# A change to a kernel

A Trainium2 kernel in raw Bass. Each change is traced through the code before it is run; then its result is given, and at the end why.

## The inputs

From the reference program:

~~~python
D_MODEL = 1024
BATCH = 1
SEQ = 1024
DEPTH = 2
A_HEADS = 4
A_HEAD_DIM = 64
A_WIDTH = A_HEADS * 2 * A_HEAD_DIM
Q_BLOCK = 128
B_WIDTH = 512
B_GROUPS = 4
B_GROUP_DIM = B_WIDTH // B_GROUPS
B_CHUNK = 128
C_HEADS = 8
C_HEAD_DIM = 64
C_WIDTH = C_HEADS * C_HEAD_DIM
C_PATTERNS = ((128, 1), (512, 4), (2048, 16))
C_BLOCK = 128
N_BRANCH = 3
BRANCH_WIDTH = 512
IN_COLS = 4 * A_WIDTH + 3 * B_WIDTH + 4 * C_WIDTH + N_BRANCH * D_MODEL
ROPE_THETA = 500000.0
ROPE_FRAC = 4
EPS = 1e-6
N_META = 16
D_MIX = 1024
FOURIER_HEADS = 4
FOURIER_HEAD_DIM = 64
D_FOURIER = FOURIER_HEADS * FOURIER_HEAD_DIM
POOL_WINDOWS = (2, 4, 8, 16)
N_POOL_GROUPS = 4
POOL_GROUP_DIM = 64
D_POOL = N_POOL_GROUPS * POOL_GROUP_DIM
MLA_HEADS = 4
QK_NOPE_DIM = 128
QK_ROPE_DIM = 64
V_HEAD_DIM = 128
D_ATTN = MLA_HEADS * V_HEAD_DIM
Q_LORA_RANK = 384
KV_LORA_RANK = 256
ROPE_THETA_2 = 10000.0
QUERY_BLOCK = 128
NORM_EPS = 1e-6
_drawn_inputs = setup_inputs
def setup_inputs(seed=0):
    out = dict(first_inputs(seed))
    for name, value in second_inputs(seed + 1).items():
        if name != "x":
            out[name + "_2"] = value
    return out
def setup_inputs(seed=0):
    import zlib
    import numpy as np
    out = dict(_drawn_inputs(seed))
    spreads = {}
    factors = {'lam_q1': 2.75,
     'lam_k1': 3.082,
     'lam_q2': 3.207,
     'subln_g': 4.276,
     'sgu_ln_g': 7.336,
     'sgu_ln_b': 8.0,
     'norm_w_2': 4.424,
     'pool_scale_2': 8.0,
     'q_norm_w_2': 8.0,
     'kv_norm_w_2': 8.0,
     'final_norm_w_2': 2.832}
    for name, (base, spread) in spreads.items():
        noise = np.random.default_rng([zlib.crc32(name.encode()), seed]).standard_normal(out[name].shape)
        drawn = base * np.exp(spread * noise) if base else spread * noise
        out[name] = __import__('jax').numpy.asarray(drawn.astype(out[name].dtype))
    for name, factor in factors.items():
        out[name] = (out[name] * factor).astype(out[name].dtype)
    return out
~~~

## The kernel

This version passes the check below. Parts that the changes do not touch are left out, as marked.

~~~python
import math
from contextlib import ExitStack
import numpy as np
import concourse.bass as bass
from concourse import mybir
F32 = mybir.dt.float32
F32R = mybir.dt.float32r
I32 = mybir.dt.int32
ALU = mybir.AluOpType
ACT = mybir.ActivationFunctionType
AX = mybir.AxisListType
P = 128
D = 1024
S = 1024
# ... lines 15 to 36 left out
TC1 = [(0, 512), (512, 512)]
# ... lines 38 to 47 left out
class Engine:
# ... lines 49 to 51 left out
    def wait(self, *marks):
        for m in marks:
            if isinstance(m, list):
                self.wait(*m)
            elif m is not None:
                self.queue.append((m, None, 0))
        return self
    def do(self, fn, sem=None, step=1):
        sem = sem or self.name
        self.counts[sem] = self.counts.get(sem, 0) + step
        self.queue.append((sem, fn, step))
        return (sem, self.counts[sem])
# ... lines 64 to 67 left out
    def replay(self, eng, sems):
        waited = {}
        for at, fn, step in self.queue:
            if fn is None:
# ... lines 72 to 74 left out
            else:
                fn(eng).then_inc(sems[at], step)
class Shared:
    pass
def state(nc, t, order, stop):
    env = Shared()
    env.counts = {}
    env.pe, env.act, env.dve, env.pool, env.sp = (Engine(n, env.counts) for n in ENGINES)
    env.engine = {"dve": env.dve, "pool": env.pool}
    env.nc, env.t, env.order, env.stop = nc, t, order, stop
    env.used = []
    env.loaded = 0
    env.weights_split, env.weights_used, env.stage_split = {}, {}, {}
    env.bank = 0
    env.bank_emptied = [None, None]
    env.pt_emptied = None
    env.po_emptied = None
    env.fillers = []
    env.offset = {}
    env.gate_stored = {}
    alloc(env)
    return env
def at(env, name, off, shape, dt=F32):
# ... lines 98 to 100 left out
    env.offset[name] = end
    return env.nc.alloc_sbuf_tensor_at(name, list(shape), dt, offset=off)
def alloc(env):
# ... lines 104 to 106 left out
    env.h0 = o
    env.H = (at(env, "Hhi", o, [P, 8, S], F32R), at(env, "Hlo", o + 32768, [P, 8, S], F32R))
    env.ob = at(env, "ob", o + 65536, [P, P])
    o += 66560
    env.y0 = o
    env.Y = (at(env, "Yhi", o, [P, 4, L2], F32R), at(env, "Ylo", o + 16640, [P, 4, L2], F32R))
    env.X = at(env, "X", o, [P, 8, L2])
    o += 33280
    env.stage = [at(env, f"stage{i}", o + 4096 * i, [P, 1024]) for i in range(NS)]
    o += 4096 * NS
    env.W = []
# ... lines 118 to 120 left out
    env.ident = at(env, "ident", o, [P, P])
    o += 512
    env.ones = at(env, "ones", o, [P, P])
    o += 512
    env.vec = at(env, "vec", o, [P, 128])
    o += 512
    env.st = at(env, "st", o, [P, 192])
    o += 768
    env.free0 = o
    env.pj = [nc.alloc_psum_tensor(f"pj{i}", (P, 512), F32) for i in range(2)]
    env.pS = nc.alloc_psum_tensor("pS", (P, 2048), F32)
    env.pt = nc.alloc_psum_tensor("pt", (P, 512), F32)
    env.po = nc.alloc_psum_tensor("po", (P, 512), F32)
def load(env, c):
    assert c < NR or c - NR in env.weights_used
# ... lines 136 to 140 left out
    th = env.pool.wait(got, env.weights_used.get(c - NR)).do(lambda e: e.tensor_scalar(hi, stage, 1.0, 0.0, ALU.mult, ALU.add))
    tl = env.pool.wait(th).do(lambda e: e.tensor_tensor(lo, stage, hi.bitcast(F32), ALU.subtract))
    env.stage_split[c] = tl
    env.weights_split[c] = tl
def weights(env, key):
    i = len(env.used)
    env.used.append(key)
    if env.order is not None:
        assert env.order[i] == key
        while env.loaded <= min(i + NR - 1, len(env.order) - 1):
            load(env, env.loaded)
            env.loaded += 1
    return i, env.W[i % NR], env.weights_split.get(i)
def passes(env, ps, w, r, ks, first=True, last=True):
    todo = []
    for wa, ra in ks:
        todo += [(wa(w[0]), ra(r[0])), (wa(w[0]), ra(r[1])), (wa(w[1]), ra(r[0]))]
    def fn(e):
        for i, (a, b) in enumerate(todo):
            m = e.matmul(ps, a, b, start=first and i == 0, stop=last and i == len(todo) - 1)
        return m
    return fn
def unit(env, w, koff, K, r, t0, n, *waits):
    b = env.bank
    env.bank = 1 - b
    ks = [(lambda x, k=k: x[:, koff + k * P:koff + k * P + P], lambda x, k=k: x[:, k, t0:t0 + n])
          for k in range(K)]
    ps = env.pj[b][:, 0:n]
    tok = env.pe.wait(env.bank_emptied[b], *waits).do(passes(env, ps, w, r, ks))
    return b, ps, tok
def chunk(env, key, tcs, evac, koff=0, K=8, r=None, rtok=None):
    box = {}
    def one(i):
        if i == 0:
            box["w"] = weights(env, key)
        ci, w, wt = box["w"]
        t0, n = tcs[i]
        toks = rtok if rtok is not None else env.h_ready
        b, ps, tok = unit(env, w, koff, K, r or env.H, t0, n, wt, toks[i])
        if i == len(tcs) - 1:
            env.weights_used[ci] = tok
        env.bank_emptied[b] = evac(ps, tok, i, t0, n)
    return [lambda i=i: one(i) for i in range(len(tcs))]
# ... lines 184 to 186 left out
def fill(env, n=1):
    for _ in range(n):
        if env.fillers:
            env.fillers.pop(0)()
def split(env, src, hi, lo, *waits, eng="dve", scale=None):
    th = env.act.wait(*waits).do(lambda e: e.activation(hi, src, ACT.Copy, scale=1.0 if scale is None else scale))
# ... lines 193 to 196 left out
def rstd(env, acc, acctok, tiles, count, diag, RS, *waits):
# ... lines 198 to 201 left out
    def sums(e):
        for i, (t0, n) in enumerate(tiles):
            m = e.matmul(env.po[0:n, i:i + 1], acc[:, t0:t0 + n], env.ones[:, 0:1], start=True, stop=True)
        return m
    ts = env.pe.wait(acctok, env.po_emptied, env.const, *waits).do(sums)
# ... lines 207 to 212 left out
    env.po_emptied = tv
    tp = [env.pool.wait(tv, env.const).do(lambda e, a=a, b=b: e.tensor_tensor(
# ... lines 215 to 217 left out
    for i, (t0, n) in enumerate(tiles):
        td.append(env.dve.wait(tp, *waits).do(lambda e, i=i, n=n: e.tensor_scalar(
            diag[0:n, i, 0:n], env.ident[0:n, 0:n], st[0:n, 16 + i:17 + i], None, ALU.mult)))
    env.diag_built = td[-1]
# ... lines 222 to 224 left out
    for b, tl in enumerate(banks):
        ps = env.pj[env.bank]
        bi = env.bank
        env.bank = 1 - bi
        def bc(e, i=i, tl=tl, ps=ps):
            o = 0
            for j, (t0, n) in enumerate(tl):
# ... lines 232 to 234 left out
        tok = env.pe.wait(td[i:i + len(tl)], env.bank_emptied[bi]).do(bc)
        t0 = tl[0][0]
        n = sum(x for _, x in tl)
        tc = env.act.wait(tok, *waits).do(lambda e, ps=ps, t0=t0, n=n: e.activation(RS[:, t0:t0 + n], ps[:, 0:n], ACT.Copy))
        env.bank_emptied[bi] = tc
# ... lines 240 to 242 left out
def normalise(env, X, x_ready, RS, rtok, tcs, gain, tmps, *waits):
    rel = [None] * len(tmps)
    env.h_ready = []
    n_ = 0
    for t0, n in tcs:
        toks = []
        for k in range(8):
            i = n_ % len(tmps)
            n_ += 1
            tmp = tmps[i][:, 0:n]
            a = env.dve.wait(x_ready, rtok, rel[i], *waits).do(lambda e, k=k, tmp=tmp, t0=t0, n=n: e.scalar_tensor_tensor(
                out=tmp, in0=X[:, k, t0:t0 + n], scalar=gain(k), in1=RS[:, t0:t0 + n],
                op0=ALU.mult, op1=ALU.mult))
            rel[i] = split(env, tmp, env.H[0][:, k, t0:t0 + n], env.H[1][:, k, t0:t0 + n], a, *waits,
                                eng="pool" if k % 3 == 2 else "dve")
            toks.append(rel[i])
        env.h_ready.append(toks)
def alloc1(env):
    o = env.free0
    env.cos = at(env, "cos", o, [P, S]); o += 4096
    env.sin = at(env, "sin", o, [P, S]); o += 4096
    env.mask = {"a": at(env, "mA", o, [P, S]), "c": at(env, "mC", o + 4096, [P, S])}; o += 8192
    env.s1 = o
    env.qk = {n: (at(env, f"{n}hi", o + 8192 * i, [P, S], F32R), at(env, f"{n}lo", o + 8192 * i + 4096, [P, S], F32R))
               for i, n in enumerate("qk")}
    o += 16384
    env.V = [at(env, f"V{i}", o + 4096 * i, [P, 8, P]) for i in range(2)]; o += 8192
    env.Z = at(env, "Z", o, [P, S]); o += 4096
    env.tmp = [at(env, f"tmp{i}", o + 2048 * i, [P, 512]) for i in range(4)]; o += 8192
    env.Pm = [[at(env, f"P{i}{m}", o + 8192 * i + 4096 * m, [P, S]) for m in range(2)] for i in range(2)]
    o += 16384
    env.PT = [at(env, f"PT{m}", o + 4096 * m, [P, 8, P]) for m in range(2)]; o += 8192
    o = env.s1
    env.U = at(env, "U", o, [P, 4, S]); o += 16384
    env.VT = at(env, "VT", o, [P, 4, S]); o += 16384
    env.bt = [at(env, f"bt{i}", o + 2048 * i, [P, 512]) for i in range(6)]; o += 12288
    env.vb = (at(env, "vbhi", o, [P, 512], F32R), at(env, "vblo", o + 2048, [P, 512], F32R)); o += 4096
    env.wc = (at(env, "wchi", o, [P, 4, P], F32R), at(env, "wclo", o + 2048, [P, 4, P], F32R)); o += 4096
    env.brow = [at(env, f"brow{i}", o + 2048 * i, [P, 512]) for i in range(3)]; o += 6144
    o = env.s1
    env.RS = at(env, "RS1", o, [P, S])
    env.diag = at(env, "diag1", o + 4096, [P, 8, P])
    env.ntmp = [at(env, f"ntmp1{i}", o + 8192 + 2048 * i, [P, 512]) for i in range(4)]
    env.TH = [at(env, f"TH{i}", o + 4096 * i, [P, S]) for i in range(4)]; o += 16384
    env.Mb = [at(env, f"Mb{i}", o + 4096 * i, [P, S]) for i in range(2)]; o += 8192
    env.mt = [at(env, f"mt{i}", o + 2048 * i, [P, 512]) for i in range(2)]; o += 4096
    env.xr = [at(env, f"xr{i}", o + 4096 * i, [P, S]) for i in range(2)]; o += 8192
    env.acc = at(env, "acc1", o, [P, S]); o += 4096
    env.sq = [at(env, f"sq1{i}", o + 2048 * i, [P, 512]) for i in range(2)]; o += 4096
    o = env.s1
    env.posi = at(env, "posi", o, [P, S], I32)
    env.ang = [at(env, f"ang{i}", o + 4096 * (i + 1), [P, S]) for i in range(5)]
    env.lam = at(env, "lam", o + 24576, [P, DEPTH, 4, 64])
    env.lamt = at(env, "lamt", o + 24576 + 2048, [P, 64])
def phase(env):
    env.ph = [e.now() for e in (env.pe, env.act, env.dve, env.pool) if e.queue]
    return env.ph
def prologue(env):
    t = env.t
    env.diag_built = None
    env.ph = None
    c = [env.sp.dma("c0", env.ident[:, :], t["c_ident"]), env.sp.dma("c0", env.vec[:, :], t["c_vec"])]
    o1 = env.dve.do(lambda e: e.memset(env.ones[:, :], 1.0))
    env.const = [c[-1], o1]
def tables(env):
# ... lines 308 to 312 left out
    x = env.dve.wait(d, env.const).do(lambda e: e.tensor_copy(posf[:, :], env.posi[:, :]))
# ... lines 314 to 348 left out
    for l in range(DEPTH):
        lt.append(env.dve.wait(env.const).do(lambda e, l=l: e.tensor_scalar(
            vec[:, 48 + l:49 + l], vec[:, 50 + l:51 + l], 0.5 * (1.0 - LAM_INIT[l]), None, ALU.mult)))
    env.nlam = [st[:, 64 + 4 * l + 3:64 + 4 * l + 4] for l in range(DEPTH)]
    env.tabtok = [tabs, lt]
def loadmasks(env):
    env.masktok = [env.sp.wait(env.ph).dma("c3", env.mask["a"][:, :], env.t["c_masks"][0, :, :]),
                    env.sp.wait(env.ph).dma("c3", env.mask["c"][:, :], env.t["c_masks"][1, :, :])][-1]
def first_x(env):
    d = None
    toks = []
    for k in range(8):
        toks.append(env.sp.dma(f"x{k}", env.X[:, k, 0:S], env.t["xT"][k, :, :]))
    squares(env, toks, 0, TC1)
    env.x_ready = toks
def square(env, k, i, t0, n, xo, tok):
    src = env.X[:, k, xo + t0:xo + t0 + n]
    if k == 0:
        env.acctok[i] = env.act.wait(tok, env.ph).do(lambda e: e.activation(env.acc[:, t0:t0 + n], src, ACT.Square))
        return
    s = env.sqn % 2
    env.sqn += 1
    a = env.act.wait(tok, env.sq_added[s], env.ph).do(lambda e: e.activation(env.sq[s][:, 0:n], src, ACT.Square))
    env.acctok[i] = env.dve.wait(a, env.acctok[i]).do(lambda e: e.tensor_tensor(
        env.acc[:, t0:t0 + n], env.acc[:, t0:t0 + n], env.sq[s][:, 0:n], ALU.add))
    env.sq_added[s] = env.acctok[i]
def squares(env, toks, xo, tcs):
    env.acctok = {}
    env.sq_added = [None, None]
    env.sqn = 0
    for k in range(8):
        for i, (t0, n) in enumerate(tcs):
            square(env, k, i, t0, n, xo, toks[k])
def norm1(env, l):
    ph = phase(env)
    rt = rstd(env, env.acc, list(env.acctok.values()), [(i * P, P) for i in range(8)], D, env.diag, env.RS, ph)
    normalise(env, env.X, env.x_ready, env.RS, rt, TC1, lambda k: env.vec[:, 32 + 8 * l + k:33 + 8 * l + k],
                   env.ntmp, ph)
    phase(env)
def evac_qk(env, name, scale, rel):
    hi, lo = env.qk[name]
    sw, t1 = env.tmp[0], env.tmp[1]
    mask = [(i + 8) % 16 if i < 16 else i for i in range(32)]
    def evac(ps, tok, i, t0, n):
        a = env.dve.wait(tok, env.tmp_read[0], env.ph).do(lambda e: e.stream_shuffle(sw[:, :], ps, mask))
        b = env.dve.wait(tok, env.tmp_read[1], env.tabtok, env.ph).do(lambda e: e.scalar_tensor_tensor(
            out=t1[:, :], in0=ps, scalar=scale, in1=env.cos[:, t0:t0 + n], op0=ALU.mult, op1=ALU.mult))
        c = env.pool.wait(a, env.tabtok).do(lambda e: e.tensor_tensor(sw[:, :], sw[:, :], env.sin[:, t0:t0 + n], ALU.mult))
        d = env.dve.wait(b, c).do(lambda e: e.scalar_tensor_tensor(
            out=t1[:, :], in0=sw[:, :], scalar=scale, in1=t1[:, :], op0=ALU.mult, op1=ALU.add))
        env.tmp_read[0] = d
# ... lines 400 to 430 stand in the diff
    for d in range(8):
        env.gate_stored[d] = [None, None]
        def evac(ps, tok, i, t0, w, d=d):
            a = env.act.wait(tok, env.tmp_read[2], env.ph).do(lambda e: e.activation(th[:, :], ps, ACT.Tanh, scale=0.5))
            env.tmp_read[2] = env.gate_stored[d][i] = env.sp.wait(a).dma(
                "gs", env.t["gates"][l, n // 2, d, :, t0:t0 + w], th[:, :])
            return a
        units += chunk(env, ("in1", l, COL["gl"] + n * D + d * P), TC1, evac)
    return units
def evac_z(env, rel):
    th = env.tmp[2]
    def evac(ps, tok, i, t0, n):
        a = env.act.wait(tok, env.tmp_read[2], env.ph).do(lambda e: e.activation(th[:, :], ps, ACT.Tanh, scale=0.5))
        b = env.dve.wait(a, rel, env.ph).do(lambda e: e.scalar_tensor_tensor(
            out=env.Z[:, t0:t0 + n], in0=th[:, :], scalar=1.0, in1=ps, op0=ALU.add, op1=ALU.mult))
        env.tmp_read[2] = env.ztok[i] = b
        return b
    return evac
def attention(env, l, br):
    diff = br == "a"
    st, po, pt = env.st, env.po, env.pt
    env.tmp_read = [None] * 4
    env.qktok = {"q": [None] * 2, "k": [None] * 2}
    env.vtok = [[None] * 2 for _ in range(2)]
    env.ztok = [None] * 2
    env.ytok = [[], []]
    qk_used = None
    v_used = [None, None]
    z_used = [None]
    s_read = [None, None]
    turned = {}
    def pt_index(s, m):
        return s % 2 if diff else m
    def pt_of(s, m):
        return env.PT[pt_index(s, m)]
    p_used = [[None, None], [None, None]]
    pt_used = [None, None]
    mask = env.mask[br]
    key = lambda n, j: ("in1", l, COL[br + n] + j * P)
    def qk_units(j, rel):
        return (chunk(env, key("q", j), TC1, evac_qk(env, "q", -SCALE1, lambda: rel))
                + chunk(env, key("k", j), TC1, evac_qk(env, "k", 1.0, lambda: rel)))
    def v_units(j):
        return value_units(env, key("v", j), j % 2, v_used[j % 2])
    run(env, qk_units(0, None))
    run(env, v_units(0))
# ... lines 477 to 479 left out
    def scores(s):
# ... lines 481 to 484 left out
        toks = []
        for m in range(2):
            r = slice(64 * m, 64 * m + 64)
            def fn(e, r=r, m=m, nk=nk, qb=qb):
                for c0 in range(0, nk, 512):
                    n = min(512, nk - c0)
                    out = env.pS[:, 1024 * m + c0:1024 * m + c0 + n]
                    for i, (a, b) in enumerate(((0, 0), (0, 1), (1, 0))):
                        x = e.matmul(out, qhi[a][r, qb * P:qb * P + P], khi[b][r, c0:c0 + n],
                                     start=i == 0, stop=i == 2)
                return x
            toks.append(env.pe.wait(s_read[m], env.qktok["q"][qb // 4], env.qktok["k"][0], env.qktok["k"][1] if qb >= 4 else None).do(fn))
# ... lines 497 to 529 left out
    def turns(s):
# ... lines 531 to 533 left out
        for m, tok in enumerate(ready[s]):
            dst = pt_of(s, m)
            for f in range(0, nb, 4):
                c = min(4, nb - f)
                if f == 0:
                    bank, emptied = pt, env.pt_emptied
                else:
                    b = env.bank
                    env.bank = 1 - b
                    bank, emptied = env.pj[b], env.bank_emptied[b]
                def tr(e, m=m, f=f, c=c, bank=bank):
                    for i in range(c):
                        x = e.transpose(bank[:, i * P:i * P + P], env.Pm[s % 2][m][:, (f + i) * P:(f + i) * P + P],
                                        env.ident[:, :])
                    return x
                a = env.pe.wait(tok, emptied, env.const).do(tr)
                src = bank[:, 0:c * P].rearrange("p (a b) -> p a b", a=c)
                if diff or m == 0:
                    x = env.act.wait(a, pt_used[pt_index(s, m)], env.ph).do(
                        lambda e, src=src, f=f, c=c, dst=dst: e.activation(dst[:, f:f + c, :], src, ACT.Copy))
# ... lines 554 to 556 left out
                if f == 0:
                    env.pt_emptied = x
                else:
                    env.bank_emptied[b] = x
                turned[s].append(x)
            p_used[s % 2][m] = a
    def values(s):
        j, qb = steps[s]
        nb = qb + 1
        v = env.V[j % 2]
# ... lines 567 to 572 left out
            return x
        x = env.pe.wait(turned[s], env.vtok[j % 2][0], env.vtok[j % 2][1] if nb > 4 else None, env.po_emptied).do(pv)
        for m in range(1 if diff else 2):
            pt_used[pt_index(s, m)] = x
        v_used[j % 2] = x
        return x
    ob_turned = [None]
    def normal(s, pvt):
        b = stat(s)
        ob = env.ob
        if diff:
            x = env.act.wait(pvt, ob_turned[0], env.ph).do(lambda e: e.activation(
                ob[:, :], po[:, 0:P], ACT.Square, scale=st[:, b + 4:b + 5], accum_out=st[:, b + 7:b + 8]))
            x = env.dve.wait(x).do(lambda e: e.tensor_scalar(st[:, b + 8:b + 9], st[:, b + 7:b + 8], 1.0 / P, EPS,
                                                             ALU.mult, ALU.add))
            x = env.pool.wait(x, env.const).do(lambda e: e.tensor_tensor(st[:, b + 9:b + 10], st[:, b + 8:b + 9],
                                                                         env.vec[:, 0:1], ALU.pow))
            x = env.pool.wait(x).do(lambda e: e.tensor_tensor(st[:, b + 10:b + 11], st[:, b + 9:b + 10],
                                                              st[:, b + 4:b + 5], ALU.mult))
            return env.act.wait(x).do(lambda e: e.activation(ob[:, :], po[:, 0:P], ACT.Copy, scale=st[:, b + 10:b + 11]))
        for m in range(2):
            x = env.act.wait(pvt, ready[s][m], ob_turned[0], env.ph).do(lambda e, m=m: e.activation(
                ob[:, 64 * m:64 * m + 64], po[:, 64 * m:64 * m + 64], ACT.Copy, scale=st[:, b + 4 + m:b + 5 + m]))
        return x
    def finish(s, normed):
        j, qb = steps[s]
        x = ob_turned[0] = env.pe.wait(normed).do(lambda e: e.transpose(po[:, 256:384], env.ob[:, :], env.ident[:, :]))
        yt = env.tmp[3]
        c = (qb % 4) * P
        gain = env.vec[:, 48 + l:49 + l] if diff else 0.5
        x = env.dve.wait(x, env.ztok[qb // 4], env.tmp_read[3], env.ph).do(lambda e: e.scalar_tensor_tensor(
            out=yt[:, c:c + P], in0=po[:, 256:384], scalar=gain, in1=env.Z[:, qb * P:qb * P + P],
            op0=ALU.mult, op1=ALU.mult))
        env.po_emptied = x
        if qb % 4 == 3:
            h = qb // 4
            env.tmp_read[3] = split(env, yt[:, :], env.Y[0][:, j, 512 * h:512 * h + 512],
                                    env.Y[1][:, j, 512 * h:512 * h + 512], x, env.y_free)
            env.ytok[h].append(env.tmp_read[3])
        if qb == 7:
            z_used[0] = x
    scores(0)
    soft(0)
    ready[0] = combine(0)
    gates = gate_units(env, l, 0 if diff else 2)
# ... lines 618 to 627 stand in the diff
        if qb < 7:
            soft(s + 1)
        if normed:
            finish(s - 1, normed)
        if qb == 6 and j < 3:
            env.fillers = qk_units(j + 1, qktok[s + 1]) + env.fillers
            fill(env, 4)
        fill(env, 1)
        pvt = values(s)
        if qb < 7:
            ready[s + 1] = combine(s + 1)
        normed = normal(s, pvt)
        if qb == 7 and s + 1 < len(steps):
            scores(s + 1)
            soft(s + 1)
            ready[s + 1] = combine(s + 1)
            fill(env, 99)
    finish(s, normed)
    fill(env, 99)
def mixing(env, l):
    t, st, bt, po, pt = env.t, env.st, env.bt, env.po, env.pt
    ph = env.ph
    rows = [env.sp.wait(ph).dma("c4", env.brow[i][:, :], t["brows"][l, i:i + 1, :].to_broadcast([P, 512])) for i in range(3)][-1]
    d = env.sp.wait(ph).dma("c5", bt[4][:, :], t["sguT"][l, :, :])
    a = env.pool.wait(d).do(lambda e: e.affine_select(
        out=bt[4][:, :].rearrange("p (g t) -> p g t", g=4), in_=bt[4][:, :].rearrange("p (g t) -> p g t", g=4),
        compare_op=ALU.is_ge, fill=0.0, base=0, pattern=[[0, 4], [1, P]], channel_multiplier=-1))
    weights_split = split(env, bt[4][:, :].rearrange("p (g t) -> p g t", g=4), env.wc[0][:, :, :], env.wc[1][:, :, :], a, ph)
    bt_used = [None] * 6
    gn = [0]
    key = lambda n, j: ("in1", l, COL["b" + n] + j * P)
    vtok = [[None] * 2 for _ in range(4)]
    utok = [[None] * 2 for _ in range(4)]
    def gelu(dst, toks, j):
        def evac(ps, tok, i, t0, n):
            g = gn[0] % 2
            gn[0] += 1
            a, b = bt[2 * g], bt[2 * g + 1]
            x = env.act.wait(tok, bt_used[2 * g], ph).do(lambda e: e.activation(a[:, :], ps, ACT.Square))
            x = env.dve.wait(x).do(lambda e: e.tensor_scalar(a[:, :], a[:, :], GELU_A, 1.0, ALU.mult, ALU.add))
            x = env.dve.wait(x, bt_used[2 * g + 1], ph).do(lambda e: e.tensor_tensor(b[:, :], a[:, :], ps, ALU.mult))
            bt_used[2 * g] = x
            x = env.act.wait(x).do(lambda e: e.activation(b[:, :], b[:, :], ACT.Tanh, scale=GELU_C))
            x = env.dve.wait(x, ph).do(lambda e: e.scalar_tensor_tensor(
                out=dst[:, j, t0:t0 + n], in0=b[:, :], scalar=1.0, in1=ps, op0=ALU.add, op1=ALU.mult))
            bt_used[2 * g + 1] = toks[j][i] = x
            return x
        return evac
    def gate(j):
        def evac(ps, tok, i, t0, n):
            g = gn[0] % 2
            gn[0] += 1
            a = bt[2 * g]
            x = env.act.wait(tok, bt_used[2 * g], ph).do(lambda e: e.activation(a[:, :], ps, ACT.Tanh, scale=0.5))
            x = rel = env.dve.wait(x).do(lambda e: e.scalar_tensor_tensor(
                out=a[:, :], in0=a[:, :], scalar=1.0, in1=ps, op0=ALU.add, op1=ALU.mult))
            x = env.pool.wait(x, utok[j][i]).do(lambda e: e.tensor_tensor(
                env.U[:, j, t0:t0 + n], env.U[:, j, t0:t0 + n], a[:, :], ALU.mult))
            bt_used[2 * g] = utok[j][i] = x
            return rel
        return evac
    for j in range(4):
        run(env, chunk(env, key("v", j), TC1, gelu(env.VT, vtok, j)))
    for j in range(4):
        env.fillers += chunk(env, key("u", j), TC1, gelu(env.U, utok, j))
        env.fillers += chunk(env, key("z", j), TC1, gate(j))
# ... lines 694 to 696 left out
    for n in range(8):
        c = slice(n * P, n * P + P)
        def tr(e, c=c):
            for g in range(4):
                x = e.transpose(pt[:, g * P:g * P + P], env.VT[:, g, c], env.ident[:, :])
            return x
        a = env.pe.wait([v[n // 4] for v in vtok], env.pt_emptied, env.const).do(tr)
        b = 96 + 16 * (n % 4)
        x = env.dve.wait(a, ph).do(lambda e, b=b: e.bn_stats(st[:, b:b + 6], pt[:, :]))
# ... lines 706 to 708 left out
        x = env.pool.wait(x, env.const).do(lambda e, b=b: e.tensor_tensor(st[:, b + 9:b + 10], st[:, b + 8:b + 9],
                                                           env.vec[:, 0:1], ALU.pow))
        w = bt[4 + n % 2]
        x = env.dve.wait(x, lrel, bt_used[4 + n % 2], ph).do(lambda e, b=b, w=w: e.tensor_scalar(w[:, :], pt[:, :], st[:, b + 6:b + 7],
                                                               st[:, b + 9:b + 10], ALU.subtract, ALU.mult))
        env.pt_emptied = x
# ... lines 715 to 720 left out
        def mix(e):
            for g in range(4):
                for i, (p, q) in enumerate(((0, 0), (0, 1), (1, 0))):
# ... lines 724 to 730 left out
        env.po_emptied = x
        mtok[n // 4].append(x)
    fill(env, 99)
    env.ytok = [[], []]
    for i, (t0, n) in enumerate(TC1):
# ... lines 736 to 743 left out
def merge(env, l, n, first, final):
    ph = phase(env)
# ... lines 746 to 749 left out
    h_ready = [[], []]
    box = {}
    thtok = {}
    for d in range(8):
        TH, mb = env.TH[d % 4], env.Mb[d % 2]
        if first and d % 2 == 0:
            for g in (d, d + 1):
                thtok[g] = [None, None]
                def evac(ps, tok, i, t0, w, g=g):
                    thtok[g][i] = env.act.wait(tok, th_used[g % 4], ph).do(
                        lambda e: e.activation(env.TH[g % 4][:, t0:t0 + w], ps, ACT.Tanh, scale=0.5))
                    return thtok[g][i]
                run(env, chunk(env, ("in1", l, COL["gl"] + n * D + g * P), TC1, evac))
        if not first:
            ld = env.sp.wait(mb_stored[d % 2], env.mtok[d], ph).dma(f"m{d % 2}", mb[:, :], env.t["merged"][d, :, :])
            thtok[d] = [env.sp.wait(env.gate_stored[d], th_used[d % 4], ph).dma(
                f"gl{d % 4}", TH[:, :], env.t["gates"][l, n // 2, d, :, :])] * 2
        parts = []
        used = []
        for i, (t0, w) in enumerate(TC1):
            if d % 2 == 0 and i == 0:
                box["w"] = weights(env, ("wb", l, n, d // 2))
            ci, wt, wtok = box["w"]
            b, ps, tok = unit(env, wt, 512 * (d % 2), 4, env.Y, t0, w, wtok, env.ytok[i])
            env.weights_used[ci] = tok
            if first:
# ... lines 776 to 778 left out
                env.bank_emptied[b] = x
            else:
# ... lines 781 to 784 left out
                env.bank_emptied[b] = x
# ... lines 786 to 789 left out
            if not first:
                x = y
                if final:
                    x = split(env, mb[:, t0:t0 + w], env.H[0][:, d, t0:t0 + w], env.H[1][:, d, t0:t0 + w],
                              x, ph2, scale=0.5)
                    h_ready[i].append(x)
# ... lines 796 to 801 left out
    env.y_free = env.pe.now()
    phase(env)
    env.ph = env.ph + [x for x in mb_stored if x is not None]
    if final:
        env.h_ready = h_ready
def output1(env, l):
    ph = phase(env)
    xo = META if l == DEPTH - 1 else 0
    env.acctok, env.sq_added, env.sqn = {}, [None, None], 0
    ring_added = [[], []]
    env.x_ready = []
    env.restok = []
    src = env.t["xT"] if l == 0 else env.t["xres"]
    for e_ in range(8):
        ring = env.xr[e_ % 2]
        ld = env.sp.wait(ring_added[e_ % 2], env.resready[e_], ph).dma(f"r{e_ % 2}", ring[:, :], src[e_, :, :])
        toks = []
        def evac(ps, tok, i, t0, n, e_=e_, ring=ring, ld=ld, toks=toks):
            x = env.dve.wait(tok, ld, ph).do(lambda e: e.tensor_tensor(env.X[:, e_, xo + t0:xo + t0 + n], ps, ring[:, t0:t0 + n],
                                                         ALU.add))
            square(env, e_, i, t0, n, xo, x)
            toks.append(x)
            return x
        run(env, chunk(env, ("out1", l, e_), TC1, evac))
# ... lines 826 to 829 left out
    env.resready = env.restok
# ... lines 831 to 834 left out
    env.resready = [None] * 8
    env.y_free = None
    for l in range(DEPTH):
        norm1(env, l)
        env.mb_stored = [None, None]
        env.mtok = [None] * 8
        env.y_free = env.ph + list(env.restok) if l else env.ph
# ... lines 842 to 855 left out
def alloc2(env):
    h = env.h0
    env.H = (at(env, "H2hi", h, [P, 8, L2], F32R), at(env, "H2lo", h + 33280, [P, 8, L2], F32R))
    env.YA = (at(env, "YAhi", h, [P, 4, L2], F32R), at(env, "YAlo", h + 16640, [P, 4, L2], F32R))
    o = h + 33280
    env.qn = (at(env, "qnhi", o, [P, L2], F32R), at(env, "qnlo", o + 4160, [P, L2], F32R)); o += 8320
    env.qr = (at(env, "qrhi", o, [P, L2], F32R), at(env, "qrlo", o + 4160, [P, L2], F32R)); o += 8320
    env.kn = (at(env, "knhi", o, [P, L2], F32R), at(env, "knlo", o + 4160, [P, L2], F32R)); o += 8320
    v0 = at(env, "V20", o, [P, 9, P]); o += 4608
    env.yt2 = at(env, "yt2", o, [P, 352]); o += 1408
    env.rt = [at(env, f"rt{i}", o + 1056 * i, [P, 260]) for i in range(2)]
    o = env.free0
    env.cos2 = at(env, "cos2", o, [P, L2]); o += 4160
    env.sin2 = at(env, "sin2", o, [P, L2]); o += 4160
    env.s2 = o
    env.X2 = at(env, "X2", o, [P, 8, L2]); o += 33280
    env.xr2 = [at(env, f"xr2{i}", o + 4160 * i, [P, L2]) for i in range(2)]; o += 8320
    env.acc2 = at(env, "acc2", o, [P, L2]); o += 4160
    env.sq2 = [at(env, f"sq2{i}", o + 1056 * i, [P, 260]) for i in range(2)]; o += 2112
    env.RS2 = at(env, "RS2", o, [P, L2]); o += 4160
    env.diag2 = at(env, "diag2", o, [P, 9, 116]); o += 4192
    env.nt2 = [at(env, f"nt2{i}", o + 1056 * i, [P, 260]) for i in range(6)]; o += 6336
    o = env.s2
    env.fe = (at(env, "fehi", o, [P, 2, 2, LP], F32R), at(env, "felo", o + 10240, [P, 2, 2, LP], F32R))
    env.Fy = at(env, "Fy", o, [P, 2, L2])
    env.z = (at(env, "zhi", o + 8320, [P, L2], F32R), at(env, "zlo", o + 12480, [P, L2], F32R)); o += 20480
    env.A = (at(env, "Ahi", o, [P, 5, 512], F32R), at(env, "Alo", o + 10240, [P, 5, 512], F32R))
# ... lines 883 to 910 left out
def squares2(env, X, toks):
    env.acctok, env.sq_added, env.sqn = {}, [None, None], 0
    for k in range(8):
        for i, (t0, n) in enumerate(TC2):
# ... lines 915 to 926 left out
def between(env):
# ... lines 928 to 937 left out
    if env.stop == "first":
# ... lines 939 to 954 left out
def fourier_pool(env, l):
# ... lines 956 to 978 left out
    def evac_f(i):
        def evac(ps, tok, c, t0, n):
            x = env.act.wait(tok, ph).do(lambda e: e.activation(env.Fx[i][:, t0:t0 + n], ps, ACT.Copy))
            ftok[i].append(x)
            return x
        return evac
    for i in range(2):
        run(env, chunk(env, key("f", i), TC2, evac_f(i)))
    ptok = [[], []]
    def evac_p(i):
        def evac(ps, tok, c, t0, n):
            x = env.act.wait(tok, ph).do(lambda e: e.activation(env.PX[i][:, 8 + t0:8 + t0 + n], ps, ACT.Copy))
            ptok[i].append(x)
            return x
        return evac
    fetok = []
    m = HALF - 1
    for i in range(2):
        F = env.Fx[i]
        buf = env.A0[i]
        rel = None
        for part, op in ((0, ALU.add), (1, ALU.subtract)):
            w = buf[:, part, 0:m]
# ... lines 1002 to 1006 left out
    for i in range(2):
        run(env, chunk(env, key("p", i), TC2, evac_p(i)))
    atok = []
    for lt in range(5):
        def amm(e, lt=lt):
            for part in range(2):
                for i in range(2):
                    out = po[:, part * 256 + i * P:part * 256 + i * P + P]
                    for q, (a, b) in enumerate(((0, 0), (0, 1), (1, 0))):
# ... lines 1016 to 1043 left out
    z_used = [None]
    ztok = {}
    def zsplit(i, parts, S_by_row):
        toks = []
        for r, S_ in S_by_row:
            toks.append(split(env, S_[r, 8:1048], env.z[0][r, :], env.z[1][r, :], parts, z_used, atok))
# ... lines 1050 to 1055 left out
    for kc, (k0, n) in enumerate(KC):
        eo = [None] * 4
        for part in range(2):
            for piece, lts in enumerate(((0, 1, 2), (3, 4))):
                ci, w, wt = weights(env, ("dft", part, kc, piece))
                def dmm(e, part=part, lts=lts, w=w, n=n):
                    for i in range(2):
                        bank = 2 * part + i
                        out = env.pS[:, 512 * bank:512 * bank + n]
                        for lt in lts:
                            c = (lt - lts[0]) * n
                            for q, (p, r) in enumerate(((0, 0), (0, 1), (1, 0))):
# ... lines 1068 to 1070 left out
                tok = env.pe.wait(wt, atok, ps_read[2 * part:2 * part + 2], env.stage_split2).do(dmm)
                env.weights_used[ci] = tok
            eo[2 * part] = eo[2 * part + 1] = tok
        for i in range(2):
            E, O = env.pS[:, 512 * i:512 * i + n], env.pS[:, 1024 + 512 * i:1024 + 512 * i + n]
            ob = env.osb[i]
            x = env.act.wait(eo[2 + i], osb_read[i], ph).do(lambda e, ob=ob, O=O, n=n: e.activation(ob[:, 0:n], O, ACT.Copy))
# ... lines 1078 to 1102 left out
    def evac_fg(i):
        def evac(ps, tok, c, t0, n):
            g, w, rel = silu2(ps, tok)
            x = env.pool.wait(rel, fytok[i]).do(lambda e: e.tensor_tensor(w[:, :], w[:, :], env.Fy[:, i, t0:t0 + n], ALU.mult))
            gt_used[g] = split(env, w[:, :], env.Y[0][:, i, t0:t0 + n], env.Y[1][:, i, t0:t0 + n], x, env.y_free,
                                  scale=0.5)
            env.y2tok[c].append(gt_used[g])
            return rel
        return evac
    for i in range(2):
        run(env, chunk(env, key("fg", i), TC2, evac_fg(i)))
# ... lines 1114 to 1121 left out
    def pool_out(i, zs):
        for c, (t0, n) in enumerate(TC2):
            bi = env.bank
            env.bank = 1 - bi
            ps = env.pj[bi][:, 0:n]
            def pm(e, t0=t0, n=n, ps=ps):
                for q, (p, r) in enumerate(((0, 0), (0, 1), (1, 0))):
                    x = e.matmul(ps, env.pw[p][:, i, :], env.z[r][:, t0:t0 + n], start=q == 0, stop=q == 2)
                return x
            tok = env.pe.wait(zs, pwtok, env.bank_emptied[bi]).do(pm)
            z_used[0] = tok
# ... lines 1133 to 1138 left out
            env.bank_emptied[bi] = x
# ... lines 1140 to 1143 left out
    run(env, chunk(env, key("pg", 0), TC2, evac_pg))
# ... lines 1145 to 1151 left out
    run(env, chunk(env, key("pg", 1), TC2, evac_pg))
    pool_out(1, zs1)
    phase(env)
def latent(env, l):
# ... lines 1156 to 1161 left out
    def evac_c(buf, k, toks, acc, atoks):
        def evac(ps, tok, c, t0, n):
            x = env.act.wait(tok, ph).do(lambda e: e.activation(buf[:, k, t0:t0 + n], ps, ACT.Copy))
            toks[k].append(x)
            if k == 0:
                y = env.act.wait(tok, atoks["rel"], ph).do(lambda e: e.activation(acc[:, t0:t0 + n], ps, ACT.Square))
                atoks[c] = y
                return y
            g = n_[0] % 6
            n_[0] += 1
            y = env.act.wait(tok, qt_used[g], ph).do(lambda e: e.activation(qt[g][:, :], ps, ACT.Square))
            z = env.dve.wait(y, atoks[c]).do(lambda e: e.tensor_tensor(acc[:, t0:t0 + n], acc[:, t0:t0 + n], qt[g][:, :], ALU.add))
            atoks[c] = qt_used[g] = z
            return y
        return evac
    def normed(buf, parts, K, toks, atoks, gain):
        rt = rstd(env, env.accq, [atoks[c] for c in range(4)], KT, P * K, env.dgq, env.RSq, atoks["use"])
        out = []
        for t0, n in TC2:
            row = []
            for k in range(K):
                g = n_[0] % 6
                n_[0] += 1
                x = env.dve.wait(rt, toks[k], qt_used[g]).do(lambda e, g=g, k=k, t0=t0, n=n: e.scalar_tensor_tensor(
                    out=qt[g][:, :], in0=buf[:, k, t0:t0 + n], scalar=env.vec[:, gain + k:gain + k + 1],
# ... lines 1187 to 1192 left out
    aq = {"rel": None, "use": ph}
    for k in range(3):
        run(env, chunk(env, key("cq", k), TC2, evac_c(env.CQ, k, cq, env.accq, aq)))
    env.qntok = normed(env.CQ, env.QN, 3, cq, aq, 76 + 3 * l)
    ck = [[] for _ in range(2)]
    ak = {"rel": env.qntok + [env.pe.now()], "use": [env.qntok]}
# ... lines 1199 to 1201 left out
    for k in range(2):
        run(env, chunk(env, key("ckv", k), TC2, evac_c(env.CK, k, ck, env.accq, ak)))
    env.kntok = normed(env.CK, env.KN, 2, ck, ak, 82 + 2 * l)
    qt_used[0] = qt_used[1] = env.kntok
    run(env, chunk(env, ("kr2", l), TC2, kr))
    gtoks = []
    rel2 = [[qt_used[2 + i], env.kntok] for i in range(4)]
    for j in range(4):
        def evac(ps, tok, c, t0, n, j=j):
            w = qt[2 + c]
            x = env.act.wait(tok, rel2[c], ph).do(lambda e: e.activation(w[:, :], ps, ACT.Tanh, scale=0.5))
            y = env.dve.wait(x).do(lambda e: e.scalar_tensor_tensor(out=w[:, :], in0=w[:, :], scalar=1.0, in1=ps,
                                                                op0=ALU.add, op1=ALU.mult))
            rel2[c] = env.sp.wait(y).dma(f"g{c}", env.t["agate"][j, :, t0:t0 + n], w[:, :])
            return y
        run(env, chunk(env, key("ag", j), TC2, evac))
# ... lines 1218 to 1220 left out
def evac_rope(env, parts, scale, toks, rel, sw, t1, relbox):
    def evac(ps, tok, c, t0, n):
        for i, j in ((0, 32), (32, 0), (64, 96), (96, 64)):
            x = env.act.wait(tok, relbox[0], env.ph).do(lambda e, i=i, j=j: e.activation(sw[i:i + 32, 0:n], ps[j:j + 32, :], ACT.Copy))
        b = env.dve.wait(tok, x, relbox[1], env.tab2, env.ph).do(lambda e: e.scalar_tensor_tensor(
            out=t1[:, 0:n], in0=ps, scalar=scale, in1=env.cos2[:, t0:t0 + n], op0=ALU.mult, op1=ALU.mult))
        y = env.pool.wait(x, env.tab2).do(lambda e: e.tensor_tensor(sw[:, 0:n], sw[:, 0:n], env.sin2[:, t0:t0 + n], ALU.mult))
        d = env.dve.wait(b, y).do(lambda e: e.scalar_tensor_tensor(
            out=t1[:, 0:n], in0=sw[:, 0:n], scalar=scale, in1=t1[:, 0:n], op0=ALU.mult, op1=ALU.add))
        relbox[0] = d
        relbox[1] = toks[c] = split(env, t1[:, 0:n], parts[0][:, t0:t0 + n], parts[1][:, t0:t0 + n], d, rel())
        return b
    return evac
def attention2(env, l):
    st, po, pt = env.st, env.po, env.pt
# ... lines 1236 to 1240 left out
    vtok = [[None] * 9, [None] * 9]
# ... lines 1242 to 1248 left out
    def part(dst, toks, scale, rel):
        def evac(ps, tok, c, t0, n):
            toks[c] = split(env, ps, dst[0][:, t0:t0 + n], dst[1][:, t0:t0 + n], tok, rel, ph, scale=scale)
            return toks[c]
        return evac
    def rope_units(h, rel):
        return chunk(env, ("uq", l, 4 + h // 2), TC2, evac_rope(env, env.qr, -SCALE2, rtok, lambda: [rel, ph],
                                                                    env.rt[0], env.rt[1], rb),
                          K=3, r=env.QN, rtok=env.qntok)
    def q_units(h, rel):
        return chunk(env, ("uq", l, h), TC2, part(env.qn, qtok, -SCALE2, rel), K=3, r=env.QN, rtok=env.qntok)
    vt = env.P2
    def kv_units(h, rel):
        return chunk(env, ("uk", l, h), TC2, part(env.kn, ktok, None, rel), K=2, r=env.KN, rtok=env.kntok)
    def v_units(h):
        box = {}
        toks = vtok[h % 2]
        rel = v_used[h % 2]
        def one(j):
            if j == 0:
                box["w"] = weights(env, ("uv", l, h))
            ci, w, wt = box["w"]
            tiles = KT[3 * j:3 * j + 3]
            bi = env.bank
            env.bank = 1 - bi
            ps = env.pj[bi]
            def fn(e):
                for i, (t0, n) in enumerate(tiles):
                    q = 0
                    for k in range(2):
                        for a, b in ((0, 0), (1, 0), (0, 1)):
                            x = e.matmul(ps[0:n, i * P:i * P + P], env.KN[a][:, k, t0:t0 + n],
                                         w[b][:, k * P:k * P + P], start=q == 0, stop=q == 5)
                            q += 1
                return x
            tok = env.pe.wait(wt, env.kntok, env.bank_emptied[bi]).do(fn)
            if j == 2:
                env.weights_used[ci] = tok
            x = None
            full = [n for _, n in tiles]
            if full[-1] == full[0]:
                groups = [(0, 3, 116)]
            else:
                groups = [(0, 2, 116), (2, 1, full[-1])]
            xs = []
            for g0, gn, n in groups:
                xs.append(env.act.wait(tok, rel, ph).do(lambda e, g0=g0, gn=gn, n=n: e.activation(
                    env.V2[h % 2][0:n, 3 * j + g0:3 * j + g0 + gn, :],
                    ps[0:n, g0 * P:(g0 + gn) * P].rearrange("p (a b) -> p a b", a=gn), ACT.Copy)))
            for i in range(3):
                toks[3 * j + i] = xs
            env.bank_emptied[bi] = xs
        return [lambda j=j: one(j) for j in range(3)]
# ... lines 1302 to 1304 left out
    run(env, v_units(0))
# ... lines 1306 to 1309 left out
    def scores(s):
# ... lines 1311 to 1313 left out
        def fn(e):
            for c, (t0, n) in enumerate(TC2):
                out = env.pS[0:nq, 512 * c:512 * c + n]
                i = 0
                for A, B, rr in ((env.qn, env.kn, slice(0, P)), (env.qr, env.KR, r)):
                    for a, b in ((0, 0), (0, 1), (1, 0)):
                        x = e.matmul(out, A[a][rr, q0:q0 + nq], B[b][rr, t0:t0 + n], start=i == 0, stop=i == 5)
                        i += 1
            return x
        qk[s] = env.pe.wait(env.stage_split2, qtok, ktok, rtok, env.krtok).do(fn)
# ... lines 1324 to 1336 left out
    def values(s):
# ... lines 1338 to 1340 left out
        for f in range(0, 9, 4):
            tl = KT[f:f + 4]
            def tr(e, f=f, tl=tl):
                for i, (t0, n) in enumerate(tl):
                    x = e.transpose(pt[0:n, i * 116:i * 116 + nq], env.P2[s % 2][0:nq, t0:t0 + n],
                                    env.ident[0:nq, 0:nq])
                return x
            a = env.pe.wait(ex[s][0], env.pt_emptied).do(tr)
# ... lines 1349 to 1351 left out
            src = pt[0:n, 0:c * 116].rearrange("p (a b) -> p a b", a=c)[:, :, 0:nq]
            if f == 4:
                x = env.act.wait(a, pt_used, ph).do(lambda e, dst=dst, src=src: e.activation(dst, src, ACT.Copy))
            else:
                x = env.dve.wait(a, pt_used, ph).do(lambda e, dst=dst, src=src: e.tensor_copy(dst, src))
            env.pt_emptied = x
            ev.append(x)
        p_used[s % 2] = a
        def pv(e):
            for i, (t0, n) in enumerate(KT):
                x = e.matmul(po[0:nq, 0:P], env.PT2[0:n, i, 0:nq], env.V2[h % 2][0:n, i, :], start=i == 0, stop=i == 8)
            return x
        pt_used[0] = v_used[h % 2] = p = env.pe.wait(ev, vtok[h % 2], env.po_emptied).do(pv)
        return p
    def finish(s, p):
# ... lines 1367 to 1375 left out
        x = env.act.wait(p, ex[s], ob_turned, ph).do(lambda e: e.activation(ob[0:nq, :], po[0:nq, 0:P], ACT.Copy, scale=st[0:nq, b + 2:b + 3]))
        ob_turned[0] = x = env.pe.wait(x).do(lambda e: e.transpose(po[:, 256:256 + nq], ob[0:nq, :], env.ident[0:nq, 0:nq]))
# ... lines 1378 to 1387 left out
    for s, (h, q) in enumerate(steps):
        if q == 0 and h < 3:
            env.fillers += v_units(h + 1)
        if s + 1 < len(steps):
# ... lines 1392 to 1395 left out
            if q == 7 and h < 3:
                rel = qk[s + 1]
                if h == 1:
                    env.fillers += rope_units(2, rel)
                env.fillers += q_units(h + 1, rel) + kv_units(h + 1, rel)
# ... lines 1401 to 1404 left out
def output2(env, l):
# ... lines 1406 to 1412 left out
    for e_ in range(8):
# ... lines 1414 to 1416 left out
        def evac(ps, tok, i, t0, n, e_=e_, ring=ring, ld=ld, toks=toks):
            x = env.dve.wait(tok, ld, ph).do(lambda e: e.tensor_tensor(env.X2[:, e_, t0:t0 + n], ps, ring[:, t0:t0 + n], ALU.add))
            square2(env, env.X2, e_, i, t0, n, x)
            toks.append(x)
            return x
        run(env, chunk(env, ("out2", l, e_), TC2, evac, r=R, rtok=ytok))
# ... lines 1423 to 1428 left out
def second_block(env):
# ... lines 1430 to 1444 left out
    for k in range(8):
        for i, (t0, n) in enumerate(TC2):
# ... lines 1447 to 1450 left out
def build(env):
# ... lines 1452 to 1455 left out
    if env.stop == "first":
# ... lines 1457 to 1495 left out
def constants():
# ... lines 1497 to 1503 left out
    rel = q - (np.arange(S)[None, :] - 896)
    masks = np.zeros((2, P, S), np.float32)
    masks[0] = np.where(rel >= 0, 0.0, BIG)
    w = (rel >= 0) * ((rel <= 128) * 1 + ((rel % 4 == 0) & (rel <= 512)) * 1 + (rel % 16 == 0) * 1)
# ... lines 1508 to 1516 left out
def constants2():
# ... lines 1518 to 1530 left out
    for g, w in enumerate((2, 4, 8, 16)):
# ... lines 1532 to 1543 left out
def stream(order, a):
    out = np.zeros((len(order), P, 1024), np.float32)
    dft = dft_tokens()
    for i, key in enumerate(order):
# ... lines 1548 to 1597 left out
SHAPES = {"merged": (8, P, S), "gates": (DEPTH, 2, 8, P, S), "xres": (8, P, S), "xres2": (8, P, L2), "agate": (4, P, L2)}
# ... lines 1599 to 1618 left out
~~~

## The check

Each version is built for the chip and then run in the instruction-level simulator with its race detector on. The run must end, and the outputs must be finite and agree with the reference within bounds. A version can fail by a data race, a semaphore race, a deadlock, NaN or inf, wrong values, a read of memory that it has not written, or a refusal by the build. The simulator fills memory that was never written with NaN and refuses most reads of bytes that still belong to an earlier tile.

## Change 1, to the kernel above

~~~diff
--- before.py
+++ after.py
@@ -400,31 +400,26 @@
         env.tmp_read[1] = env.qktok[name][i] = split(env, t1[:, :], hi[:, t0:t0 + n], lo[:, t0:t0 + n], d, rel(), env.ph)
         return b
     return evac
+def both(first, second):
+    def run_both():
+        first()
+        second()
+    return run_both
 def value_units(env, key, buf, rel):
-    box = {}
-    toks, H = env.vtok[buf], env.H
-    def one(i):
-        if i == 0:
-            box["w"] = weights(env, key)
-        ci, w, wt = box["w"]
-        b = env.bank
-        env.bank = 1 - b
-        ps = env.pj[b]
-        def fn(e):
+    toks = env.vtok[buf]
+    copied = {}
+    def evac(ps, tok, i, t0, n):
+        copied[i] = env.act.wait(tok, env.tmp_read[i], env.ph).do(lambda e: e.activation(env.tmp[i][:, :], ps, ACT.Copy))
+        return copied[i]
+    def turn(i):
+        def tr(e):
             for c in range(4):
-                t0 = 512 * i + c * P
-                todo = [(x, y, k) for k in range(8) for x, y in ((0, 0), (1, 0), (0, 1))]
-                for q, (x, y, k) in enumerate(todo):
-                    m = e.matmul(ps[:, c * P:c * P + P], H[x][:, k, t0:t0 + P], w[y][:, k * P:k * P + P],
-                                 start=q == 0, stop=q == len(todo) - 1)
+                m = e.transpose(env.pt[:, c * P:c * P + P], env.tmp[i][:, c * P:c * P + P], env.ident[:, :])
             return m
-        tok = env.pe.wait(env.bank_emptied[b], wt, env.h_ready[i]).do(fn)
-        if i == 1:
-            env.weights_used[ci] = tok
-        toks[i] = env.act.wait(tok, rel, env.ph).do(lambda e: e.activation(
-            env.V[buf][:, 4 * i:4 * i + 4, :], ps[:, :].rearrange("p (a b) -> p a b", a=4), ACT.Copy))
-        env.bank_emptied[b] = toks[i]
-    return [lambda i=i: one(i) for i in range(2)]
+        env.tmp_read[i] = env.pe.wait(copied[i], env.pt_emptied, env.const).do(tr)
+        env.pt_emptied = toks[i] = env.act.wait(env.tmp_read[i], rel, env.ph).do(lambda e: e.activation(
+            env.V[buf][:, 4 * i:4 * i + 4, :], env.pt[:, :].rearrange("p (a b) -> p a b", a=4), ACT.Copy))
+    return chunk(env, key, TC1, evac) + [lambda: turn(0), lambda: turn(1)]
 def gate_units(env, l, n):
     th = env.tmp[2]
     units = []
@@ -618,10 +613,9 @@
     normed = None
     for s, (j, qb) in enumerate(steps):
         if qb == 0:
-            env.fillers += chunk(env, key("z", j), TC1, evac_z(env, z_used))
-            if j < 3:
-                env.fillers += v_units(j + 1)
-            env.fillers += gates[4 * j:4 * j + 4]
+            z, g = chunk(env, key("z", j), TC1, evac_z(env, z_used)), gates[4 * j:4 * j + 4]
+            v = v_units(j + 1) if j < 3 else []
+            env.fillers += z + v[0:2] + [both(u, x) for u, x in zip(g, v[2:4])] + g[len(v) // 2:]
         if qb < 7:
             scores(s + 1)
         turns(s)
~~~

### Trace

1. Diff inventory.
- Hunk 1 adds `both`, which runs two closures in order.
- Hunk 1 also rewrites `value_units`. It now goes through `chunk`, whose `evac` copies a `pj` bank into `env.tmp[i]` on ACT. Two `turn` units transpose `env.tmp[i]` into `env.pt` on PE, and ACT copies `pt` into `env.V[buf]`. It touches `tmp[0]`, `tmp[1]`, `tmp_read[0..1]`, `pt`, `pt_emptied`, `pj` and `vtok`.
- Hunk 2 rebuilds the filler list: z units, the first two v units, gates paired with turns, then the remaining gates.

2. Does the new product give the same V? The old code had H as stationary and `w[y][:, k*P:k*P+P]` as moving, so its output was tokens by features. `unit` takes `x[:, koff + k * P:koff + k * P + P]` of w as stationary with koff 0, the same slice, and `x[:, k, t0:t0 + n]` of H as moving. The result is features by 512 tokens. The three hi/lo pairs over k = 0..7 are the same set. `tr` turns columns c*128..c*128+127 of `tmp[i]` into tokens by features at `pt[:, c*P:c*P+P]`. The copy puts them at `V[buf][:, 4*i+c, :]`, which is token block 4i+c, as before. Values agree.

3. Operand legality. `tmp[i]` is [128,512] F32 in SBUF and `ps` is 512 fp32 columns, so ACT copies PSUM to SBUF at matching shape. The transposes read F32 SBUF with `env.ident` F32 and write F32 into `pt`, a single 2 KiB bank. ACT reads `pt` as [128,4,128] and writes a slice of V of shape [P,4,P]. GpSimd is not involved. No accumulation crosses the four transposes, so cleared `has_written` bits do not matter. All operands are legal, and nothing new is allocated.

4. Is `tmp[0]`/`tmp[1]` shared unsafely with `evac_qk`, where `sw, t1 = env.tmp[0], env.tmp[1]`? The copy waits on `env.tmp_read[i]` at emission. After `run(env, qk_units(0, None))`, `tmp_read[0]` is `d`, the last reader of `sw`, and `tmp_read[1]` is the split of `t1`. Thus `copied[0]` and `copied[1]` wait on exactly those readers. `turn(i)` then sets `tmp_read[i]` to the PE transpose. A later shuffle waits on `env.tmp_read[0]` and the later `t1` write on `env.tmp_read[1]`, so both follow the transposes.

5. The dangerous window lies between `copied[i]` and `turn(i)`: in it `tmp_read[i]` still holds the old mark. Would an `evac_qk` emitted there overwrite `tmp[i]`? For j = 0 the list is z0, z1, v0, v1, (g0,t0), (g1,t1), g2, g3. With one `fill(env, 1)` per step, qb 0 takes z0, qb 1 z1, qb 2 v0, qb 3 v1, qb 4 (g0,t0), and qb 5 (g1,t1). At qb 6 `env.fillers = qk_units(...) + env.fillers` places four q/k units before g2, and `fill(env, 4)` pops them. Both turns have already been emitted. Any extra fill in an unseen line would only pop the turns sooner. The window closes with one trip to spare at qb 6.

6. Middle trip j = 1: the copies come after the q/k units of j = 1, which ran at qb 6 of j = 0. `copied[0]` waits on the `d` of k's second half and `copied[1]` on its split. That order holds. For j = 3 no v units exist: `v` is empty, `zip` gives nothing, `g[0:]` is all four gates, and no q/k unit follows.

7. Do other users touch `tmp[0]` or `tmp[1]`? The gates and z use `env.tmp[2]`, and `finish` uses `env.tmp[3]`. The bodies of `soft` and `combine` are partly left out (lines 497 to 529), and nothing is assumed of them.

8. PSUM `pt`: `turns` waits on `env.pt_emptied` through `emptied` when f is 0, and sets `env.pt_emptied = x` after each evacuation. `turn(i)` reads `env.pt_emptied` when it runs, not when it is built, so it waits on the latest evacuation. It then replaces it with its own ACT copy, and the next `turns` waits on that. No filler runs inside the loops of `turns`, so a turn cannot fall between a transpose and its evacuation. The PSUM page of the Trainium skill makes any two engines in one bank and quadrant a collision. Here PE writes `pt` only after ACT or DVE has finished with it, and ACT reads only after `env.tmp_read[i]`, the PE mark.

9. That PE mark is incremented by the last of four transposes. The TensorE page of the Trainium skill states that matmuls complete in program order, so the mark covers all four. The ACT copy into V therefore sees the whole bank.

10. The `pj` banks: `chunk` stores `env.bank_emptied[b] = evac(...)`, which is `copied[i]`, the only reader of the bank. `unit` waits on it before reuse. Safe.

11. V's write-after-read and readiness. `rel` is `v_used[j % 2]`, taken at `v_units(j + 1)` when qb is 0. The last user of buffer (j+1)%2 is `values` at qb 7 of j-1, already emitted. The V copy waits on it. `vtok` for j+1 is filled at qb 4 and qb 5, before `values` of the next j reads `env.vtok[j % 2][0]`. Its list `toks` is the same object. The order holds, and initially `run(env, v_units(0))` emits all four units.

12. Weight order and the ring assertion: `assert c < NR or c - NR in env.weights_used`. Calls come as z, v, gate d, then next q, next k, gate d+1, the order the old list gave. The v chunk sets `weights_used` at i = 1, before g0 requests its chunk. g0 and g1 complete one gate before the q/k units, and g2 has not begun. The old list popped six units before qb 6 as well: z, z, v, v, g0, g1. No half-used chunk is left open.

13. Deadlock? Every wait in `turn` and `evac` names a mark emitted earlier, such as the chunk matmul, the copy, the previous `pt` evacuation, old `v_used`. Each queue is replayed in emission order, so no cycle arises. The semaphores are the same per-engine counters.

14. Closures: `turn(i)` has its own `i`, `both(u, x)` binds its arguments, `copied` is per call, and `evac` receives `i`. A turn reads `copied[i]` after the corresponding chunk unit has run. H is now read as `env.H` at unit time. It is the same pair throughout attention, since `fill(env, 99)` empties the list before the function ends.

15. Phase edges: the copy into `tmp` waits on `env.ph`, and so does the V copy. The transposes are PE entries, so `phase` in `merge` covers them through PE's `now()` before TH and the other overlays reuse the space.

16. Weighing. No fault was found. The riskiest access is ACT's write of `tmp[0..1]` being held until its transpose, beside `evac_qk`. It is closed by the pairing in `[both(u, x) for u, x in zip(g, v[2:4])]`, which emits the turns by qb 5, and by the waits on `env.tmp_read[0]` and `env.tmp_read[1]`. The remaining doubt is the unseen bodies of `soft` and `combine`. The forecast is a pass.

Verdict before the run: it passes the check (chance of passing: 91 in 100).

### Result

The version passed the check.

## Why change 1 passed

A near version failed with a data race:

~~~text
RaceCondition: Single-core race (core 0)
READ(tmp1_79) without proper synchronization with prior op WRITE(tmp1_79) which is DVE instruction #315, but this READ is only synchronized with DVE instructions through #311.
Prior Instruction I-26015 : DVE TensorScalarPtr wait:S[s_dve]>=293 out=[dt.float32@tmp1_79_set:[[512, 128], [1, 512]]] in=[dt.float32@pj1_set:[[512, 128], [1, 512]], 1, dt.float32@cos_67_set:[[1024, 128], [1, 512]]] op0=AluOpType.mult reverse0=False op1=AluOpType.mult reverse1=False apply_transpose=False is_tensor_scalar_addr=False is_scalar_tensor_tensor=True is_tensor_tensor_scan=False negate_second_output=False  update:S[s_dve]++1
[cut]
~~~

From that version to this one:

~~~diff
--- before.py
+++ after.py
@@ -616,5 +616,5 @@
             z, g = chunk(env, key("z", j), TC1, evac_z(env, z_used)), gates[4 * j:4 * j + 4]
             v = v_units(j + 1) if j < 3 else []
-            env.fillers += [z[0], z[1]] + v[0:2] + g[0:1] + [both(u, x) for u, x in zip(v[2:4], g[1:3])] + g[1 + len(v) // 2:]
+            env.fillers += z + v[0:2] + [both(u, x) for u, x in zip(g, v[2:4])] + g[len(v) // 2:]
         if qb < 7:
             scores(s + 1)
~~~

The easiest place to break is the gap between `copied[i]`, which fills `env.tmp[i]`, and `turn(i)`, which reads it. In that gap `env.tmp_read[i]` still holds the old mark, so an `evac_qk` emitted there may write `tmp[0]` or `tmp[1]` without waiting for the transpose. The transpose in turn waits only on `copied[i]`, `env.pt_emptied` and `env.const`. The rule comes from the code: a reader is protected only if its mark, or a later mark that covers it, is recorded before the next writer is emitted.

One `fill(env, 1)` runs per step, so six list entries are popped at qb 0 to 5. At qb 6 the four q/k units go in front and `fill(env, 4)` pops them. In the passing list, `[both(u, x) for u, x in zip(g, v[2:4])]` makes entries five and six g0 with turn 0 and g1 with turn 1, so both turns precede the q/k units.

The near version puts g0 alone fifth, turn 0 with g1 sixth and turn 1 with g2 seventh. Turn 1 therefore follows `evac_qk`. The message fits: a read of tmp1 is unordered against DVE #315, the `scalar_tensor_tensor` with `cos` that writes `t1`. The reader's instruction is cut from the message; it is likely turn 1's PE transpose.

The trace in hindsight. The forecast was right, and step 5 decided it by listing the six pops before the q/k units.

Step 5 is false in one phrase, "with one trip to spare at qb 6": turn 1 is in the sixth and last entry popped before them, at qb 5, so no entry is spare. The near version, one entry later, raced.

Steps 7 and 8 rested partly on left-out lines: the bodies of `soft` and `combine`, and parts of `turns`. The pass shows no fault there in the simulator. It leaves the chip unsettled; that was not run.

To carry over. When a one-step evacuation is split into a copy to a shared scratch tile and a later queued read, count the queue pops to confirm that the read's mark is recorded before the scratch tile's next writer is emitted.
